# A change to a kernel

A Trainium2 kernel in raw Bass. Each change is traced through the code before it is run; then its result is given, and at the end why.

## The inputs

From the reference program:

~~~python
D_MODEL = 1024
BATCH = 1
SEQ = 256
DEPTH = 2
M_HEADS = 4
M_HEAD_DIM = 64
M_WIDTH = M_HEADS * M_HEAD_DIM
A_HEADS = 8
A_HEAD_DIM = 64
A_WIDTH = A_HEADS * A_HEAD_DIM
S_GROUPS = 16
S_GROUP_DIM = 16
S_WIDTH = S_GROUPS * S_GROUP_DIM
S_STATE = 64
D_MIX = M_WIDTH + A_WIDTH + S_WIDTH
CONV_K = 4
M_CHUNK = 64
MOBA_BLOCK = 256
MOBA_TOPK = 3
MOBA_QCHUNK = 32
ROPE_THETA = 500000.0
ROPE_DIM = A_HEAD_DIM // 4
N_GROUPS = 4
EXPERTS_PER_GROUP = 8
N_EXPERTS = N_GROUPS * EXPERTS_PER_GROUP
EXPERT_TOPK = 2
D_EXPERT = 512
DISPATCH_BLOCK = 128
EPS = 1e-6
COL_SIZES = [M_WIDTH, M_WIDTH, M_WIDTH, M_WIDTH, M_HEADS, M_HEADS,
             A_WIDTH, A_WIDTH, A_WIDTH,
             S_WIDTH]
D_IN = int(sum(COL_SIZES))
COL_SPLITS = [int(c) for c in np.cumsum(COL_SIZES)[:-1]]
kernel_name = "hymba_style_mlstm_moba_s5_hmoe"
F32 = jnp.float32
~~~

The reference program's inputs, by name, type and shape:

~~~text
x: float32 [1, 256, 1024]
norm1_g: float32 [2, 1024]
w_in: float32 [2, 1024, 2824]
m_bias_i: float32 [2, 4]
m_bias_f: float32 [2, 4]
m_conv_w: float32 [2, 4, 512]
m_conv_b: float32 [2, 512]
m_out_g: float32 [2, 4, 64]
a_q_g: float32 [2, 64]
a_k_g: float32 [2, 64]
a_out_g: float32 [2, 8, 64]
s_a_re: float32 [2, 16, 64]
s_a_im: float32 [2, 16, 64]
s_b_re: float32 [2, 16, 64, 16]
s_b_im: float32 [2, 16, 64, 16]
s_c_re: float32 [2, 16, 16, 64]
s_c_im: float32 [2, 16, 16, 64]
s_d: float32 [2, 16, 16]
s_log_dt: float32 [2, 16]
s_glu_w: float32 [2, 256, 256]
s_glu_b: float32 [2, 256]
s_out_g: float32 [2, 16, 16]
w_out: float32 [2, 1024, 1024]
norm2_g: float32 [2, 1024]
r_group_w: float32 [2, 1024, 4]
r_group_b: float32 [2, 4]
r_expert_w: float32 [2, 1024, 32]
r_expert_b: float32 [2, 32]
e_w_gate: float32 [2, 32, 1024, 512]
e_w_up: float32 [2, 32, 1024, 512]
e_w_down: float32 [2, 32, 512, 1024]
~~~

## The kernel

This version passes the check below. Parts that the changes do not touch are left out, as marked.

~~~python
from contextlib import ExitStack
import numpy as np
import concourse.bass as bass
from concourse import mybir
L = 2
T = 256
D = 1024
P = 128
NT = T // P
KD = D // P
DIN = 2824
MH, AH, HD = 4, 8, 64
SG, SH, SS = 16, 16, 64
ST = SG * SS // P
# ... lines 15 to 23 left out
TURN = 6.283185
ROUND = 12582912.0
# ... lines 26 to 32 left out
C_IDENT = 0
# ... lines 34 to 38 left out
C_T = 768
# ... lines 40 to 46 left out
NC = C_MHALF + 2
R_CW, R_CB, R_MG, R_AG, R_SG, R_SD, R_GB, R_LR, R_LI, R_DT = 0, 16, 20, 22, 26, 28, 30, 32, 40, 48
NR = 56
# ... lines 50 to 71 left out
def build(nc, out, consts, x, norm1_g, w_in, m_bias_i, m_bias_f, m_conv_w, m_conv_b, m_out_g, a_q_g, a_k_g, a_out_g,
          s_a_re, s_a_im, s_b_re, s_b_im, s_c_re, s_c_im, s_d, s_log_dt, s_glu_w, s_glu_b, s_out_g, w_out, norm2_g,
          r_group_w, r_group_b, r_expert_w, r_expert_b, e_w_gate, e_w_up, e_w_down):
    with ExitStack() as ctx:
        def sb(name, shape, dt=F32):
            return ctx.enter_context(nc.sbuf_tensor(name, shape, dt))
        def sem(name):
            return ctx.enter_context(nc.semaphore(name))
        ring = sb("ring", [P, 3, 8192])
        flat = ring[:, :, :].rearrange("p q n -> p (q n)")
        cst = sb("cst", [P, NC])
# ... lines 83 to 85 left out
        mixT = sb("mixT", [P, KD, T])
        rows = sb("rows", [R_DT, P])
        ldt = sb("ldt", [ST, 2 + P])
        pc = sb("pc", [P, NR])
# ... lines 90 to 95 left out
        qk = sb("qk", [P, NT, 2, 512])
        qkT = sb("qkT", [P, 2, 4, T])
        av = sb("av", [P, NT, 512])
        scr = sb("scr", [P, 1024])
        conv = sb("conv", [P, 4, T + 3])
        qkm = sb("qkm", [P, 4, T])
        vm = sb("vm", [P, NT, T])
        so = sb("so", [P, NT, T])
        tab = sb("tab", [P, 2, ST, T])
        uT = sb("uT", [P, 2, T])
        bT = sb("bT", [P, 4, P])
        cT = sb("cT", [P, 4, P])
# ... lines 108 to 110 left out
        before = sb("before", [1, 2])
        idx = sb("idx", [P, 2, NT, 8], U32)
        gain = av[:, :, :].rearrange("p a n -> p (a n)")
        bmat = bc[:, 0, :, :].rearrange("p r (i h) -> p r i h", h=SH)
# ... lines 115 to 117 left out
        rnd = mixT[:, 0:4, :]
        bu = xs[:, 0, :].rearrange("p (b c t) -> p b c t", b=2, c=2)
        zz = xs[:, 1, :].rearrange("p (b c t) -> p b c t", b=2, c=2)
# ... lines 121 to 134 left out
        PS = ctx.enter_context(nc.psum_tensor("PS", [P, 8, 512], F32))
        ident = cst[:, C_IDENT:C_IDENT + P]
        ones = cst[:, C_ONES:C_ONES + P]
        eps = cst[:, C_EPS:C_EPS + 1]
# ... lines 139 to 162 left out
        s_bb = sem("B_discrete")
        s_bTp = sem("B_turned")
        s_bT = sem("BT_ready")
        s_dt = sem("steps_exponent")
# ... lines 167 to 173 stand in the diff
        s_cvz = sem("conv_zeros")
        s_cy = sem("conv_done")
        s_ce = sem("conv_exp")
# ... lines 177 to 179 left out
        s_aq = sem("aqk_copied")
        s_av = sem("av_ready")
# ... lines 182 to 196 left out
        s_mixm = sem("m_mixed")
# ... lines 198 to 201 left out
        s_qT = sem("qkT_ready")
# ... lines 203 to 213 left out
        s_bup = sem("bu_product")
        s_bu = sem("bu_copied")
        s_wi = sem("w_im")
        s_zi = sem("z_scanned")
        s_xr = sem("state_re")
        s_xi = sem("state_im")
        s_y = sem("y_product")
# ... lines 221 to 260 left out
        def wait_product(eng, product, n):
            s, per, c = product
            eng.wait_ge(s, n * per + c)
# ... lines 264 to 266 left out
        mag, phih, phil, dtc, fr, fi, den, t0, t1 = (sc(8 + 8 * i) for i in range(9))
        emt = small[:, 80:88].rearrange("p (j h) -> p j h", j=NT)
        aT = small[:, 88:104].rearrange("p (j w h) -> p j w h", j=NT, w=2)
        mden = small[:, 104:112].rearrange("p (j h) -> p j h", j=NT)
# ... lines 271 to 314 left out
            return ap[bass.ds(l, 1)]
        block = ctx.enter_context(nc.Block())
        def wait_apart(eng, s, value):
# ... lines 318 to 323 stand in the diff
            h0 = (0, 4, 1, 5)[u - 2]
            return 1, T, range(h0, h0 + 3, 2)
        def load_small(eng, l):
            eng.dma_start(gain, at(norm1_g, l)[0:1, :].broadcast_to([P, D])).then_inc(s_gain[0], 16)
            n = 0
            def par(dst, src):
                nonlocal n
                n += 1
                eng.dma_start(dst, src).then_inc(s_par, 16)
            def row(r, src, k):
                par(rows[r:r + k, :], src)
            row(R_LR, at(s_a_re, l).rearrange("l (i a) s -> (l i) (a s)", a=2), ST)
            row(R_LI, at(s_a_im, l).rearrange("l (i a) s -> (l i) (a s)", a=2), ST)
# ... lines 337 to 339 left out
            row(R_MG, at(m_out_g, l).rearrange("l (c h) d -> (l c) (h d)", h=2), 2)
# ... lines 341 to 344 left out
            for r, (b, c) in enumerate(((s_b_re, s_c_re), (s_b_im, s_c_im))):
                par(bmat[:, r], at(b, l).rearrange("l (i a) s h -> (l a s) i h", a=2))
# ... lines 347 to 350 left out
            par(qkg[:, 0, :], at(a_q_g, l).broadcast_to([P, HD]))
            par(qkg[:, 1, :], at(a_k_g, l).broadcast_to([P, HD]))
            par(rw[:, :, 0:4], at(r_group_w, l).rearrange("l (p k) n -> (l p) k n", k=KD))
            par(rw[:, :, 4:36], at(r_expert_w, l).rearrange("l (p k) n -> (l p) k n", k=KD))
            par(rb[:, 0:4], at(r_group_b, l).broadcast_to([P, 4]))
# ... lines 356 to 358 left out
        def _(sp):
# ... lines 360 to 406 left out
            with sp.Fori(0, L - 1) as l:
                layer(l, False)
            layer(L - 1, True)
# ... lines 410 to 415 stand in the diff
            def rsqrt_rows(n):
                pool.wait_ge(s_ss, n + 1)
                pool.tensor_tensor(rs, ss, cst[:, C_MHALF:C_MHALF + 2], ALU.pow).then_inc(s_rs, 1)
# ... lines 419 to 448 stand in the diff
                    if i >= 2:
                        pool.wait_ge(s_xr, ST * l + (i - 1))
                    pool.tensor_tensor(ptmp[:, 0, :], tab[:, 0, i, :], bu[:, b, 1, :], ALU.mult)
                    pool.tensor_tensor(ptmp[:, 1, :], tab[:, 1, i, :], bu[:, b, 0, :], ALU.mult)
                    pool.drain()
                    pool.tensor_tensor(zz[:, b, 1, :], ptmp[:, 0, :], ptmp[:, 1, :], ALU.subtract).then_inc(s_wi, 1)
                    pool.drain()
                def turn_out(i):
                    b = i % 2
                    pool.wait_ge(s_zi, ST * l + (i + 1))
                    pool.tensor_tensor(ptmp[:, 0, :], tab[:, 1, i, :], zz[:, b, 0, :], ALU.mult)
                    pool.tensor_tensor(ptmp[:, 1, :], tab[:, 0, i, :], zz[:, b, 1, :], ALU.mult)
                    pool.drain()
                    pool.tensor_tensor(bu[:, b, 1, :], ptmp[:, 0, :], ptmp[:, 1, :], ALU.add).then_inc(s_xi, 1)
                    pool.drain()
                pool.wait_ge(s_tab, 2 * l + 1)
                turn_in(0)
                for i in range(ST):
                    if i + 1 == ST // 2:
                        pool.wait_ge(s_tab, 2 * l + 2)
                    if i + 1 < ST:
                        turn_in(i + 1)
                    turn_out(i)
                wait_apart(pool, s_pv, 6 * l + 6)
                pool.dma_start(gain, at(norm2_g, l)[0:1, :].broadcast_to([P, D])).then_inc(s_gain[1], 16)
                rsqrt_rows(2 * l + 1)
        @block.scalar
        def _(act):
            def slots(S, n):
                act.wait_ge(S.gath, n + 1)
                act.copy(xTe, PS[:, 0:2, :].rearrange("p b n -> p (b n)")).then_inc(S.xte, 1)
                wait_product(act, S.gate, n)
                act.activation(es, PS[:, 2, :], ACT.Exp, scale=-1.0).then_inc(S.eg, 1)
                act.wait_ge(S.hps, n + 1)
                act.copy(hTe, PS[:, 4, :]).then_inc(S.hte, 1)
                wait_product(act, S.down, n)
                act.copy(Y, PS[:, 6:8, :].rearrange("p b n -> p (b n)")).then_inc(S.ys, 1)
            def half_turned(n, j):
                for b in (1, 3):
                    act.wait_ge(s_xT, 8 * n + 4 * j + b + 1)
                    act.copy(hT[:, 2 * b:2 * b + 2, :].rearrange("p k t -> p (k t)"), PS[:, b, :]).then_inc(s_hTa, 1)
            act.dma_start(cst[:, :], consts).then_inc(s_cst, 16)
            act.dma_start(xres[:, :, :], x_v).then_inc(s_x, 16)
            act.wait_ge(s_cst, 16)
            with act.Fori(0, L) as l:
                half_turned(l, 0)
                act.wait_ge(s_pc, l + 1)
                act.activation(dtc, pc[:, R_DT:R_DT + ST], ACT.Exp).then_inc(s_dt, 1)
                act.wait_ge(s_lr, l + 1)
                act.activation(mag, t0, ACT.Exp).then_inc(s_mag, 1)
                act.wait_ge(s_pj, 12 * l + 1)
                act.copy(uT[:, :, :].rearrange("p a n -> p (a n)"), PS[:, 0, :]).then_inc(s_uT, 1)
                act.wait_ge(s_cvz, l + 1)
                for c in range(2):
                    act.wait_ge(s_pj, 12 * l + (3 + c))
                    act.copy(conv[:, 2 * c:2 * c + 2, 3:T + 3],
                             PS[:, 2 + c, :].rearrange("p (a t) -> p a t", a=2)).then_inc(s_cv, 1)
                act.wait_ge(s_cTp, l + 1)
                act.copy(cT[:, :, :].rearrange("p a n -> p (a n)"), PS[:, 5, :]).then_inc(s_cT, 1)
# ... lines 508 to 511 left out
                for j in range(NT):
                    act.wait_ge(s_pj, 12 * l + (5 + j))
                    act.copy(vm[:, j, :], PS[:, j, 0:256]).then_inc(s_vm, 1)
                    act.activation(so[:, j, :], PS[:, j, 256:512], ACT.Exp, scale=-1.0).then_inc(s_oe, 1)
                act.wait_ge(s_cy, l + 1)
                act.activation(scr[:, :], qkm[:, :, :].rearrange("p c t -> p (c t)"), ACT.Exp,
                               scale=-1.0).then_inc(s_ce, 1)
                for a in range(2):
# ... lines 520 to 525 stand in the diff
                    return act.activation(out_, out_, ACT.Exp, scale=-0.5)
                def copy_bu(i):
                    act.wait_ge(s_bup, ST * l + (i + 1))
                    if i >= 2:
                        act.wait_ge(s_y, ST * l + (i - 1))
# ... lines 531 to 536 stand in the diff
                        act.wait_ge(s_pm, MH * l + (h - 1))
                    act.activation(dec[:, h % 2, 0:256], PS[:, 4, 0:256], ACT.Exp, bias=aT[:, 0, 0, h:h + 1])
                    act.activation(dec[:, h % 2, 256:384], PS[:, 4, 256:384], ACT.Exp,
                                   bias=aT[:, 1, 0, h:h + 1]).then_inc(s_de, 1)
# ... lines 541 to 561 stand in the diff
                    if u >= 2:
                        act.wait_ge(s_pTp, 6 * l + (u - 1))
                    for i, h in enumerate(hs):
                        last = act.activation(prob[:, u % 2, w * i:w * i + w], PS[:, u % 2, w * i:w * i + w], ACT.Exp,
# ... lines 566 to 572 stand in the diff
                act.wait_ge(s_ge, l + 1)
                act.activation(scr[:, 512:1024], scr[:, 512:1024], ACT.Exp, scale=-1.5957691216057308).then_inc(s_gx, 1)
                act.wait_ge(s_glu, l + 1)
                for c in range(2):
                    last = act.activation(scr[:, 512 + T * c:512 + T * c + T], PS[:, 6, T * c:T * c + T], ACT.Exp,
                                          bias=ngb[:, c:c + 1], scale=-1.0)
                last.then_inc(s_glx, 1)
                act.wait_ge(s_ym, l + 1)
                act.activation(scr[:, 512:1024], PS[:, 7, :], ACT.Ln, bias=eps)
                act.drain()
                act.activation(scr[:, 512:1024], scr[:, 512:1024], ACT.Exp, scale=-0.5).then_inc(s_yr, 1)
# ... lines 584 to 596 left out
        def _(dve):
# ... lines 598 to 645 left out
            def bcast(ap, n):
                return ap.unsqueeze(len(ap.shape)).broadcast_to(list(ap.shape) + [n])
            dve.wait_ge(s_cst, 16)
            dve.wait_ge(s_x, 16)
            with dve.Fori(0, L) as l:
                dve.wait_ge(s_par, l * (16 * NPAR) + 16 * NPAR)
                V.tensor_copy(ldt[:, 2:2 + P].rearrange("i (a s) -> i a s", a=2),
                              ldt[:, 0:2].unsqueeze(2).broadcast_to([ST, 2, SS])).then_inc(s_dr, 1)
                norm_rows(2 * l, l, 0)
                dve.wait_ge(s_pcp, l + 1)
                V.tensor_copy(pc[:, :], PS[:, 4, 0:NR]).then_inc(s_pc, 1)
                V.drain()
                cm = scr[:, 0:512].rearrange("p (r c a s) -> p r c a s", r=2, c=2, a=2)
                msk = cst[:, C_CMASK:C_CMASK + P].rearrange("p (a s) -> p a s", a=2)
                for r, sign in enumerate((1.0, -1.0)):
                    for c in range(2):
                        last = V.scalar_tensor_tensor(cm[:, r, c], msk, sign,
                                                      cmat[:, r, c, :].unsqueeze(1).broadcast_to([P, 2, SS]),
                                                      ALU.mult, ALU.mult)
                last.then_inc(s_cm, 1)
                V.tensor_scalar(ngb, pc[:, R_GB:R_GB + 2], -1.0, None, ALU.mult)
                lr, li = pc[:, R_LR:R_LR + ST], pc[:, R_LI:R_LI + ST]
                dve.wait_ge(s_dt, l + 1)
                V.tensor_tensor(t0, lr, dtc, ALU.mult).then_inc(s_lr, 1)
                V.tensor_tensor(t1, li, dtc, ALU.mult)
                V.drain()
                V.tensor_scalar(t1, t1, 0.15915494309189535, None, ALU.mult)
                V.drain()
                V.tensor_scalar(phih, t1, ROUND, -ROUND, ALU.add, ALU.add)
                V.drain()
                V.tensor_tensor(t1, t1, phih, ALU.subtract)
                V.drain()
                V.tensor_scalar(phih, t1, GRID, -GRID, ALU.add, ALU.add)
                V.drain()
                V.tensor_tensor(phil, t1, phih, ALU.subtract).then_inc(s_phi, 1)
                dve.wait_ge(s_pj, 12 * l + 2)
                gf, gn, gl, gB, ga, gM = (gr[:, i, :] for i in range(6))
                V.tensor_scalar(gf, PS[0:MH, 1, 256:512], bi[:, 1:2], None, ALU.add)
# ... lines 684 to 689 stand in the diff
                    V.tensor_scalar(qkm[:, c, :], conv[:, c, 0:T], pc[:, R_CW + c:R_CW + c + 1],
                                    pc[:, R_CB + c:R_CB + c + 1], ALU.mult, ALU.add)
                for k in range(1, 4):
# ... lines 693 to 695 left out
                    for c in range(4):
                        last = V.scalar_tensor_tensor(qkm[:, c, :], conv[:, c, k:k + T],
                                                      pc[:, R_CW + 4 * k + c:R_CW + 4 * k + c + 1], qkm[:, c, :],
# ... lines 699 to 701 left out
                V.scalar_tensor_tensor(gf, gf, 0.0, gl, ALU.min, ALU.subtract)
                V.drain()
                V.tensor_tensor_scan(gB, cst[0:MH, C_ONES:C_ONES + 1].broadcast_to([MH, T]), gf, 0.0, ALU.mult, ALU.add)
                V.drain()
                V.tensor_tensor(ga, ga, gB, ALU.subtract)
# ... lines 707 to 709 left out
                V.scalar_tensor_tensor(gB, gB, -1.0, gM, ALU.mult, ALU.subtract)
                V.tensor_scalar(gM, gM, -1.0, None, ALU.mult).then_inc(s_gm, 1)
                dve.wait_ge(s_ce, l + 1)
                qf = qkm[:, :, :].rearrange("p c t -> p (c t)")
                V.tensor_scalar(scr[:, :], scr[:, :], 1.0, None, ALU.add)
                V.drain()
                V.reciprocal(scr[:, :], scr[:, :])
                V.drain()
                V.tensor_tensor(qf, qf, scr[:, :], ALU.mult).then_inc(s_qkm, 1)
                dve.wait_ge(s_oe, 2 * l + 2)
                sf = so[:, :, :].rearrange("p j n -> p (j n)")
                V.tensor_scalar(sf, sf, 1.0, None, ALU.add)
                V.drain()
# ... lines 723 to 728 stand in the diff
                        V.tensor_tensor(scr[:, 0:512], qk[:, j, a, :], qk[:, j, a, :], ALU.mult)
                        V.drain()
                        last = V.tensor_reduce(qss[:, j, a, :], scr[:, 0:512].rearrange("p (h d) -> p h d", h=AH), X,
# ... lines 732 to 737 stand in the diff
                        dve.wait_ge(s_qr, l + 1)
                    v = qk[:, j, a, :].rearrange("p (h d) -> p h d", h=AH)
                    V.tensor_tensor(v, v, bcast(qss[:, j, a, :], HD), ALU.mult)
                    V.drain()
                    V.tensor_tensor(v, v, qkg[:, a, :].unsqueeze(1).broadcast_to([P, AH, HD]), ALU.mult)
                    V.drain()
                    cs = cst[:, C_COS + 8 * j:C_COS + 8 * j + 8].unsqueeze(1).broadcast_to([P, AH, 8])
                    sn = cst[:, C_SIN + 8 * j:C_SIN + 8 * j + 8].unsqueeze(1).broadcast_to([P, AH, 8])
                    w = scr[:, 0:256].rearrange("p (n h d) -> p n h d", n=4, h=AH)
                    V.tensor_tensor(w[:, 0], v[:, :, 0:8], cs, ALU.mult)
                    V.tensor_tensor(w[:, 1], v[:, :, 8:16], sn, ALU.mult)
                    V.tensor_tensor(w[:, 2], v[:, :, 8:16], cs, ALU.mult)
                    V.tensor_tensor(w[:, 3], v[:, :, 0:8], sn, ALU.mult)
                    V.drain()
# ... lines 752 to 806 stand in the diff
                V.tensor_copy(mden, PS[:, 5, 384:392].rearrange("p (j h) -> p j h", j=NT))
                V.drain()
                V.scalar_tensor_tensor(mden, mden, -1.0, mden, ALU.mult, ALU.max)
                V.drain()
                V.tensor_tensor(mden, mden, emt, ALU.max)
                V.drain()
# ... lines 813 to 829 stand in the diff
                hf_ = qkm[:, 0:2, :].rearrange("p c n -> p (c n)")
                V.tensor_tensor(hf_, hf_, sf, ALU.mult).then_inc(s_hm, 1)
# ... lines 832 to 864 stand in the diff
                    dve.wait_ge(s_as, 6 * l + (u + 1))
                    V.tensor_reduce(m, PS[:, u % 2, :].rearrange("p (h k) -> p h k", k=w), X, ALU.max)
# ... lines 867 to 873 left out
                def heads(j):
                    dve.wait_ge(s_pv, 6 * l + (2 if j == 0 else 6))
                    dve.wait_ge(s_pr, 6 * l + (2 if j == 0 else 6))
                    V.reciprocal(ars[:, j, :], ars[:, j, :])
                    V.drain()
                    o = qk[:, j, 0, :].rearrange("p (h d) -> p h d", h=AH)
                    V.tensor_tensor(o, PS[:, 4 + j, :].rearrange("p (h d) -> p h d", h=AH), bcast(ars[:, j, :], HD), ALU.mult)
                    V.drain()
                    V.tensor_tensor(scr[:, 512:1024], qk[:, j, 0, :], qk[:, j, 0, :], ALU.mult)
                    V.drain()
                    V.tensor_reduce(oss[:, j, :], scr[:, 512:1024].rearrange("p (h d) -> p h d", h=AH), X,
# ... lines 885 to 920 stand in the diff
                    for i in range(2):
                        last = V.tensor_scalar(mixT[:, 2 + 2 * c + i, :], PS[:, 2 + c, T * i:T * i + T],
                                               pc[:, R_AG + 2 * c + i:R_AG + 2 * c + i + 1], None, ALU.mult)
                    last.then_inc(s_mixa, 1)
                dve.wait_ge(s_y, ST * l + ST)
                dve.wait_ge(s_xi, ST * l + ST)
                y_, e_ = scr[:, 0:512], scr[:, 512:1024]
                for c in range(2):
                    V.scalar_tensor_tensor(y_[:, T * c:T * c + T], uT[:, c, :], pc[:, R_SD + c:R_SD + c + 1],
# ... lines 930 to 939 left out
                V.reciprocal(e_, e_)
# ... lines 941 to 945 left out
                V.reciprocal(e_, e_)
# ... lines 947 to 973 left out
                V.tensor_tensor(pex, lg[:, :, 0:4], gmx[:, :, 0:1].broadcast_to([P, NT, 4]), ALU.subtract).then_inc(s_rg, 1)
# ... lines 975 to 987 left out
                V.tensor_tensor(dif, emx[:, :, 1:2], emx[:, :, 0:1], ALU.subtract).then_inc(s_rv, 1)
# ... lines 989 to 1057 left out
        def _(pe):
# ... lines 1059 to 1133 left out
            with pe.Fori(0, L) as l:
# ... lines 1135 to 1137 left out
                pe.transpose(PS[:, 4, R_DT:NR], ldt[:, 2:2 + P], ident[0:ST, 0:ST]).then_inc(s_pcp, 1)
# ... lines 1139 to 1182 left out
                def decay(h):
                    if h == 0:
                        pe.wait_ge(s_gT, l + 1)
                    else:
                        pe.wait_ge(s_de, MH * l + h)
                    for o, t0_, n in ((0, 0, T), (T, P, P)):
                        pe.matmul(PS[:, 4, o:o + n], cst[0:MH, C_SEL + P * h:C_SEL + P * h + P],
                                  gr[:, 5, t0_:t0_ + n], start=True, stop=False)
                        last = pe.matmul(PS[:, 4, o:o + P], mqk, ident, start=False, stop=True)
                    last.then_inc(s_dp, 1)
                def score(h):
                    r = slice(64 * (h % 2), 64 * (h % 2) + 64)
                    for o, s0, t0_, n in ((0, 0, 0, T), (T, P, P, P)):
                        last = pe.matmul(PS[:, 5, o:o + n], qkm[r, 2 + h // 2, s0:s0 + P], qkm[r, h // 2, t0_:t0_ + n],
                                         start=True, stop=True)
                    last.then_inc(s_sp, 1)
                def turn_b():
                    pe.wait_ge(s_bb, l + 1)
                    for i in range(4):
                        last = pe.transpose(PS[:, 6, P * i:P * i + P], scr[:, 512 + P * i:512 + P * i + P], ident)
                    last.then_inc(s_bTp, 1)
                def bu_product(i):
                    r = slice(32 * (i % 4), 32 * (i % 4) + 32)
                    if i == 0:
                        pe.wait_ge(s_bT, l + 1)
                    else:
                        pe.wait_ge(s_bu, ST * l + i)
                    for c in range(2):
                        last = pe.matmul(PS[:, 6, T * c:T * c + T], bT[r, 2 * c + i // 4, :], uT[r, i // 4, :],
                                         start=True, stop=True)
                    last.then_inc(s_bup, 1)
                def v_part(h):
# ... lines 1215 to 1217 left out
                    if h % 2 == 0:
                        pe.wait_ge(s_aq, 4 * l + (j + 1))
                    for k in range(4 * (h % 2), 4 * (h % 2) + 4):
                        last = pe.matmul(PS[:, 2 + j, :], hT[:, k, P * j:P * j + P], wchunk(5)[:, k, 0:512],
# ... lines 1222 to 1242 stand in the diff
                        pe.matmul(dst(1), pm[:, P:T], rhs(0), start=True, stop=False)
                        last = pe.matmul(dst(1), pm[:, T:T + P], rhs(1), start=False, stop=True)
# ... lines 1245 to 1257 stand in the diff
                                  qkT[r, 1, h // 2, 0:w], start=True, stop=False)
                        last = pe.matmul(PS[:, u % 2, w * i + w - P:w * i + w], ident, mqk, start=False, stop=True)
                    last.then_inc(s_as, 1)
# ... lines 1261 to 1288 stand in the diff
                        pe.wait_ge(s_pT, 6 * l + (u - 1))
                    for i in range(4):
                        last = pe.transpose(PS[:, 2 + u % 2, P * i:P * i + P], prob[:, u % 2, P * i:P * i + P], ident)
                    last.then_inc(s_pTp, 1)
                def values(u):
                    j, w, hs = unit(u)
                    pe.wait_ge(s_pT, 6 * l + (u + 1))
                    for i, h in enumerate(hs):
                        for k in range(w // P):
# ... lines 1298 to 1333 stand in the diff
                        for j in range(NT):
                            o = T * i + P * j
                            last = pe.transpose(PS[:, 2 + c, o:o + P], qk[:, j, 0, P * (2 * c + i):P * (2 * c + i) + P],
                                                ident)
                    last.then_inc(s_onT, 1)
                def out_part(j, ks):
                    for n2 in range(2):
                        for k in ks:
                            last = pe.matmul(PS[:, 2 * j + n2, :], mixT[:, k, P * j:P * j + P],
# ... lines 1343 to 1348 left out
                for co in range(2):
                    for ci in range(2):
                        last = pe.matmul(PS[:, 6, T * co:T * co + T], gluw[:, ci, P * co:P * co + P],
                                         scr[:, T * ci:T * ci + T], start=ci == 0, stop=ci == 1)
# ... lines 1353 to 1355 left out
                for c in range(2):
                    last = pe.matmul(PS[:, 7, T * c:T * c + T], cst[:, C_BLK:C_BLK + P], scr[:, 512 + T * c:512 + T * c + T],
# ... lines 1358 to 1376 left out
                pe.matmul(PS[0:1, 1, P:P + MAXU], euc, ident[:, 0:MAXU], start=True, stop=True).then_inc(s_eup, 1)
# ... lines 1378 to 1404 left out
~~~

## The check

Each version is built for the chip and then run in the instruction-level simulator with its race detector on. The run must end, and the outputs must be finite and agree with the reference within bounds. A version can fail by a data race, a semaphore race, a deadlock, NaN or inf, wrong values, a read of memory that it has not written, or a refusal by the build. The simulator fills memory that was never written with NaN and refuses most reads of bytes that still belong to an earlier tile.

## Change 1, to the kernel above

~~~diff
--- before.py
+++ after.py
@@ -167,7 +167,8 @@
         s_lr = sem("decay_exponents")
         s_mag = sem("decays_ready")
         s_phi = sem("turns_ready")
-        s_frac = sem("phases_ready")
+        s_fracv = sem("phases_by_vector")
+        s_frac = sem("phases_by_gpsimd")
         s_tab = sem("tables_ready")
         s_uT = sem("uT_ready")
         s_cv = sem("conv_filled")
@@ -318,6 +319,7 @@
             value = eng.to_reg(value)
             eng.wait_ge(s_cst, 16)
             eng.wait_ge(s, value)
+        QK_BANK = (1, 2, 3, 1)
         def unit(u):
             if u < 2:
                 return 0, P, range(u, AH, 2)
@@ -410,6 +412,28 @@
             sp.wait_ge(s_xf, L + 1)
             sp.dma_start(out_v, xres[:, :, :]).then_inc(s_out, 16)
             sp.wait_ge(s_out, 16)
+        def phases(eng, hf, tmp):
+            r = slice(4 * hf, 4 * hf + 4)
+            tt = cst[:, C_T:C_T + T].unsqueeze(1).broadcast_to([P, 4, T])
+            s, c = tab[:, 1, r, :], tab[:, 0, r, :]
+            eng.tensor_tensor(s, tt, phih[:, r].unsqueeze(2).broadcast_to([P, 4, T]), ALU.mult)
+            eng.drain()
+            eng.tensor_scalar(c, s, ROUND, -ROUND, ALU.add, ALU.add)
+            eng.drain()
+            eng.tensor_tensor(s, s, c, ALU.subtract)
+            eng.tensor_tensor(tmp, tt, phil[:, r].unsqueeze(2).broadcast_to([P, 4, T]), ALU.mult)
+            eng.drain()
+            eng.tensor_tensor(s, s, tmp, ALU.add)
+            eng.drain()
+            eng.tensor_scalar(c, s, ROUND, -ROUND, ALU.add, ALU.add)
+            eng.drain()
+            eng.tensor_tensor(s, s, c, ALU.subtract)
+            eng.drain()
+            eng.tensor_scalar(c, s, 0.25, None, ALU.add)
+            eng.drain()
+            eng.tensor_scalar(tmp, c, ROUND, -ROUND, ALU.add, ALU.add)
+            eng.drain()
+            return eng.tensor_tensor(c, c, tmp, ALU.subtract)
         @block.gpsimd
         def _(pool):
             pool.wait_ge(s_cst, 16)
@@ -419,30 +443,7 @@
             with pool.Fori(0, L) as l:
                 rsqrt_rows(2 * l)
                 pool.wait_ge(s_phi, l + 1)
-                for hf in range(2):
-                    r = slice(4 * hf, 4 * hf + 4)
-                    tt = cst[:, C_T:C_T + T].unsqueeze(1).broadcast_to([P, 4, T])
-                    s, c = tab[:, 1, r, :], tab[:, 0, r, :]
-                    if hf == 1:
-                        pool.wait_ge(s_frac, 2 * l + 1)
-                    pool.tensor_tensor(s, tt, phih[:, r].unsqueeze(2).broadcast_to([P, 4, T]), ALU.mult)
-                    pool.drain()
-                    pool.tensor_scalar(c, s, ROUND, -ROUND, ALU.add, ALU.add)
-                    pool.drain()
-                    pool.tensor_tensor(s, s, c, ALU.subtract)
-                    pool.tensor_tensor(rnd, tt, phil[:, r].unsqueeze(2).broadcast_to([P, 4, T]), ALU.mult)
-                    pool.drain()
-                    pool.tensor_tensor(s, s, rnd, ALU.add)
-                    pool.drain()
-                    pool.tensor_scalar(c, s, ROUND, -ROUND, ALU.add, ALU.add)
-                    pool.drain()
-                    pool.tensor_tensor(s, s, c, ALU.subtract)
-                    pool.drain()
-                    pool.tensor_scalar(c, s, 0.25, None, ALU.add)
-                    pool.drain()
-                    pool.tensor_scalar(rnd, c, ROUND, -ROUND, ALU.add, ALU.add)
-                    pool.drain()
-                    pool.tensor_tensor(c, c, rnd, ALU.subtract).then_inc(s_frac, 1)
+                phases(pool, 1, rnd).then_inc(s_frac, 1)
                 def turn_in(i):
                     b = i % 2
                     pool.wait_ge(s_bu, ST * l + (i + 1))
@@ -520,6 +521,12 @@
                     for j in range(NT):
                         act.wait_ge(s_pj, 12 * l + (7 + 2 * a + j))
                         act.copy(qk[:, j, a, :], PS[:, 2 * (1 - a) + j, :]).then_inc(s_aq, 1)
+                    if a == 0:
+                        for hf, ready in enumerate((s_fracv, s_frac)):
+                            r = slice(4 * hf, 4 * hf + 4)
+                            act.wait_ge(ready, l + 1)
+                            act.activation(tab[:, 0, r, :], tab[:, 0, r, :], ACT.Sin, scale=TURN)
+                            act.activation(tab[:, 1, r, :], tab[:, 1, r, :], ACT.Sin, scale=TURN).then_inc(s_tab, 1)
                 def rms(out_, in_, w):
                     act.activation(out_, in_, ACT.Ln, bias=eps, scale=1.0 / w)
                     act.drain()
@@ -531,6 +538,9 @@
                     act.copy(bu[:, i % 2, :, :].rearrange("p c t -> p (c t)"), PS[:, 6, :]).then_inc(s_bu, 1)
                 act.wait_ge(s_gT, l + 1)
                 act.activation(emt, aT[:, :, 1, :], ACT.Exp).then_inc(s_fl, 1)
+                act.wait_ge(s_bTp, l + 1)
+                act.copy(bT[:, :, :].rearrange("p a n -> p (a n)"), PS[:, 6, :]).then_inc(s_bT, 1)
+                copy_bu(0)
                 for h in range(MH):
                     act.wait_ge(s_dp, MH * l + (h + 1))
                     if h >= 2:
@@ -541,21 +551,13 @@
                     if h == 0:
                         act.wait_ge(s_qn, l + 1)
                         rms(qss, qss, HD).then_inc(s_qr, 1)
-                    if h == 1:
-                        for hf in range(2):
-                            r = slice(4 * hf, 4 * hf + 4)
-                            act.wait_ge(s_frac, 2 * l + (hf + 1))
-                            act.activation(tab[:, 0, r, :], tab[:, 0, r, :], ACT.Sin, scale=TURN)
-                            act.activation(tab[:, 1, r, :], tab[:, 1, r, :], ACT.Sin, scale=TURN).then_inc(s_tab, 1)
-                act.wait_ge(s_bTp, l + 1)
-                act.copy(bT[:, :, :].rearrange("p a n -> p (a n)"), PS[:, 6, :]).then_inc(s_bT, 1)
-                copy_bu(0)
+                    copy_bu(1 + h)
                 for j in range(NT):
                     act.wait_ge(s_pj, 12 * l + (11 + j))
                     act.copy(av[:, j, :], PS[:, 2 + j, :]).then_inc(s_av, 1)
-                copy_bu(1)
                 act.wait_ge(s_msq, l + 1)
                 rms(mss, mss, HD).then_inc(s_mrs, 1)
+                copy_bu(5)
                 for u in range(6):
                     j, w, hs = unit(u)
                     act.wait_ge(s_mx, 6 * l + (u + 1))
@@ -566,7 +568,8 @@
                                               bias=amx[:, j, h:h + 1], scale=0.125,
                                               accum_out=ars[:, j, h:h + 1])
                     last.then_inc(s_pr, 1)
-                    copy_bu(2 + u)
+                    if u in (1, 2):
+                        copy_bu(5 + u)
                 for j in range(NT):
                     act.wait_ge(s_osq, 2 * l + (j + 1))
                     rms(oss[:, j, :], oss[:, j, :], HD).then_inc(s_ors, 1)
@@ -684,6 +687,8 @@
                 V.tensor_scalar(ga, PS[0:MH, 1, 0:256], bi[:, 0:1], None, ALU.add)
                 V.drain()
                 V.scalar_tensor_tensor(gn, gf, -1.0, gf, ALU.mult, ALU.min).then_inc(s_gf, 1)
+                phases(V, 0, qkm[:, :, :]).then_inc(s_fracv, 1)
+                V.drain()
                 for c in range(4):
                     if c % 2 == 0:
                         dve.wait_ge(s_cv, 2 * l + (c // 2 + 1))
@@ -723,6 +728,69 @@
                 V.reciprocal(sf, sf)
                 dve.wait_ge(s_gTp, l + 1)
                 V.tensor_copy(aT.rearrange("p j w h -> p (j w h)"), PS[:, 4, 0:16]).then_inc(s_gT, 1)
+                va, vb = scr[:, 0:256], scr[:, 256:512]
+                def turn_in(i):
+                    b = i % 2
+                    dve.wait_ge(s_bu, ST * l + (i + 1))
+                    if i >= 2:
+                        dve.wait_ge(s_xi, ST * l + (i - 1))
+                    V.tensor_tensor(va, tab[:, 0, i, :], bu[:, b, 0, :], ALU.mult)
+                    V.tensor_tensor(vb, tab[:, 1, i, :], bu[:, b, 1, :], ALU.mult)
+                    V.drain()
+                    V.tensor_tensor(zz[:, b, 0, :], va, vb, ALU.add)
+                    V.drain()
+                    V.tensor_tensor_scan(zz[:, b, 0, :], mag[:, i:i + 1].broadcast_to([P, T]), zz[:, b, 0, :], 0.0,
+                                         ALU.mult, ALU.add)
+                def turn_out(i):
+                    b = i % 2
+                    dve.wait_ge(s_wi, ST * l + (i + 1))
+                    V.tensor_tensor_scan(zz[:, b, 1, :], mag[:, i:i + 1].broadcast_to([P, T]), zz[:, b, 1, :], 0.0,
+                                         ALU.mult, ALU.add).then_inc(s_zi, 1)
+                    V.drain()
+                    V.tensor_tensor(va, tab[:, 0, i, :], zz[:, b, 0, :], ALU.mult)
+                    V.tensor_tensor(vb, tab[:, 1, i, :], zz[:, b, 1, :], ALU.mult)
+                    V.drain()
+                    V.tensor_tensor(bu[:, b, 0, :], va, vb, ALU.subtract).then_inc(s_xr, 1)
+                    V.drain()
+                def discrete_b():
+                    dve.wait_ge(s_tab, 2 * l + 2)
+                    dve.wait_ge(s_mag, l + 1)
+                    are, aim = scr[:, 0:8], scr[:, 8:16]
+                    V.tensor_tensor(are, mag, tab[:, 0, :, 1], ALU.mult)
+                    V.tensor_tensor(aim, mag, tab[:, 1, :, 1], ALU.mult)
+                    V.tensor_tensor(den, lr, lr, ALU.mult)
+                    V.tensor_tensor(t1, li, li, ALU.mult)
+                    V.drain()
+                    V.tensor_scalar(are, are, -1.0, None, ALU.add)
+                    V.tensor_tensor(den, den, t1, ALU.add)
+                    V.drain()
+                    V.reciprocal(den, den)
+                    V.tensor_tensor(fr, are, lr, ALU.mult)
+                    V.tensor_tensor(fi, aim, lr, ALU.mult)
+                    V.tensor_tensor(t0, aim, li, ALU.mult)
+                    V.tensor_tensor(t1, are, li, ALU.mult)
+                    V.drain()
+                    V.tensor_tensor(fr, fr, t0, ALU.add)
+                    V.tensor_tensor(fi, fi, t1, ALU.subtract)
+                    V.drain()
+                    V.tensor_tensor(fr, fr, den, ALU.mult)
+                    V.tensor_tensor(fi, fi, den, ALU.mult)
+                    V.drain()
+                    bb = scr[:, 512:1024].rearrange("p (r i a h) -> p r i a h", r=2, i=ST, a=2)
+                    pp = scr[:, 0:512].rearrange("p (n i h) -> p n i h", n=4, i=ST)
+                    V.memset(scr[:, 512:1024], 0.0)
+                    V.tensor_tensor(pp[:, 0], bmat[:, 0], bcast(fr, SH), ALU.mult)
+                    V.tensor_tensor(pp[:, 1], bmat[:, 1], bcast(fi, SH), ALU.mult)
+                    V.tensor_tensor(pp[:, 2], bmat[:, 1], bcast(fr, SH), ALU.mult)
+                    V.tensor_tensor(pp[:, 3], bmat[:, 0], bcast(fi, SH), ALU.mult)
+                    V.drain()
+                    for a in range(2):
+                        r = slice(64 * a, 64 * a + 64)
+                        V.tensor_tensor(bb[r, 0, :, a, :], pp[r, 0], pp[r, 1], ALU.subtract)
+                        last = V.tensor_tensor(bb[r, 1, :, a, :], pp[r, 2], pp[r, 3], ALU.add)
+                    last.then_inc(s_bb, 1)
+                discrete_b()
+                V.drain()
                 for a in range(2):
                     for j in range(NT):
                         dve.wait_ge(s_aq, 4 * l + (2 * a + j + 1))
@@ -732,6 +800,7 @@
                                                ALU.add)
                         V.drain()
                 last.then_inc(s_qn, 1)
+                turn_in(0)
                 def rotated(n):
                     a, j = n // 2, n % 2
                     if n == 0:
@@ -752,55 +821,22 @@
                     V.tensor_tensor(v[:, :, 0:8], w[:, 0], w[:, 1], ALU.subtract)
                     V.tensor_tensor(v[:, :, 8:16], w[:, 2], w[:, 3], ALU.add).then_inc(s_qkn, 1)
                     V.drain()
-                def discrete_b():
-                    dve.wait_ge(s_tab, 2 * l + 2)
-                    dve.wait_ge(s_mag, l + 1)
-                    are, aim = scr[:, 0:8], scr[:, 8:16]
-                    V.tensor_tensor(are, mag, tab[:, 0, :, 1], ALU.mult)
-                    V.tensor_tensor(aim, mag, tab[:, 1, :, 1], ALU.mult)
-                    V.tensor_tensor(den, lr, lr, ALU.mult)
-                    V.tensor_tensor(t1, li, li, ALU.mult)
-                    V.drain()
-                    V.tensor_scalar(are, are, -1.0, None, ALU.add)
-                    V.tensor_tensor(den, den, t1, ALU.add)
-                    V.drain()
-                    V.reciprocal(den, den)
-                    V.tensor_tensor(fr, are, lr, ALU.mult)
-                    V.tensor_tensor(fi, aim, lr, ALU.mult)
-                    V.tensor_tensor(t0, aim, li, ALU.mult)
-                    V.tensor_tensor(t1, are, li, ALU.mult)
-                    V.drain()
-                    V.tensor_tensor(fr, fr, t0, ALU.add)
-                    V.tensor_tensor(fi, fi, t1, ALU.subtract)
-                    V.drain()
-                    V.tensor_tensor(fr, fr, den, ALU.mult)
-                    V.tensor_tensor(fi, fi, den, ALU.mult)
-                    V.drain()
-                    bb = scr[:, 512:1024].rearrange("p (r i a h) -> p r i a h", r=2, i=ST, a=2)
-                    pp = scr[:, 0:512].rearrange("p (n i h) -> p n i h", n=4, i=ST)
-                    V.memset(scr[:, 512:1024], 0.0)
-                    V.tensor_tensor(pp[:, 0], bmat[:, 0], bcast(fr, SH), ALU.mult)
-                    V.tensor_tensor(pp[:, 1], bmat[:, 1], bcast(fi, SH), ALU.mult)
-                    V.tensor_tensor(pp[:, 2], bmat[:, 1], bcast(fr, SH), ALU.mult)
-                    V.tensor_tensor(pp[:, 3], bmat[:, 0], bcast(fi, SH), ALU.mult)
-                    V.drain()
-                    for a in range(2):
-                        r = slice(64 * a, 64 * a + 64)
-                        V.tensor_tensor(bb[r, 0, :, a, :], pp[r, 0], pp[r, 1], ALU.subtract)
-                        last = V.tensor_tensor(bb[r, 1, :, a, :], pp[r, 2], pp[r, 3], ALU.add)
-                    last.then_inc(s_bb, 1)
                 for h in range(MH):
                     dve.wait_ge(s_de, MH * l + (h + 1))
                     dve.wait_ge(s_sp, MH * l + (h + 1))
                     if h >= 1:
                         dve.wait_ge(s_np, MH * l + h)
                     else:
-                        dve.wait_ge(s_frac, 2 * l + 2)
+                        dve.wait_ge(s_frac, l + 1)
                     V.scalar_tensor_tensor(pm, PS[:, 5, 0:384], 0.125, dec[:, h % 2, :], ALU.mult,
                                            ALU.mult).then_inc(s_pm, 1)
                     rotated(h)
-                    if h == 1:
-                        discrete_b()
+                    if h + 1 < MH:
+                        if h == 0:
+                            turn_in(1)
+                        turn_out(h)
+                        if h > 0:
+                            turn_in(h + 1)
                 dve.wait_ge(s_np, MH * l + MH)
                 V.memset(conv[:, :, 0:3], 0.0).then_inc(s_cvz, 1)
                 dve.wait_ge(s_fl, l + 1)
@@ -813,17 +849,19 @@
                 V.reciprocal(mden, mden)
                 V.drain()
                 hm = qkm[:, 0:2, :].rearrange("p c (h d) -> p c h d", h=MH)
-                V.tensor_tensor(hm, PS[:, 7, :].rearrange("p (j h d) -> p j h d", j=NT, h=MH), bcast(mden, HD), ALU.mult)
+                V.tensor_tensor(hm, PS[:, 0, :].rearrange("p (j h d) -> p j h d", j=NT, h=MH), bcast(mden, HD), ALU.mult)
                 V.drain()
                 V.tensor_tensor(scr[:, 0:512].rearrange("p (j h d) -> p j h d", j=NT, h=MH), hm, hm, ALU.mult)
                 V.drain()
                 V.tensor_reduce(mss, scr[:, 0:512].rearrange("p (j h d) -> p j h d", j=NT, h=MH), X,
                                 ALU.add).then_inc(s_msq, 1)
+                turn_out(3)
                 for n in range(4):
                     a, j = n // 2, n % 2
                     dve.wait_ge(s_qTp, 4 * l + (n + 1))
                     V.tensor_copy(qkT[:, a, :, P * j:P * j + P],
-                                  PS[:, n, :].rearrange("p (c t) -> p c t", c=4)).then_inc(s_qT, 1)
+                                  PS[:, QK_BANK[n], :].rearrange("p (c t) -> p c t", c=4)).then_inc(s_qT, 1)
+                turn_in(4)
                 dve.wait_ge(s_mrs, l + 1)
                 V.tensor_tensor(hm, hm, bcast(mss, HD), ALU.mult)
                 V.drain()
@@ -832,33 +870,9 @@
                 def mix_m():
                     dve.wait_ge(s_hmT, l + 1)
                     for c in range(2):
-                        last = V.tensor_scalar(mixT[:, c, :], PS[:, 7, T * c:T * c + T], pc[:, R_MG + c:R_MG + c + 1],
+                        last = V.tensor_scalar(mixT[:, c, :], PS[:, 0, T * c:T * c + T], pc[:, R_MG + c:R_MG + c + 1],
                                                None, ALU.mult)
                     last.then_inc(s_mixm, 1)
-                va, vb = scr[:, 0:256], scr[:, 256:512]
-                def turn_in(i):
-                    b = i % 2
-                    dve.wait_ge(s_bu, ST * l + (i + 1))
-                    if i >= 2:
-                        dve.wait_ge(s_xi, ST * l + (i - 1))
-                    V.tensor_tensor(va, tab[:, 0, i, :], bu[:, b, 0, :], ALU.mult)
-                    V.tensor_tensor(vb, tab[:, 1, i, :], bu[:, b, 1, :], ALU.mult)
-                    V.drain()
-                    V.tensor_tensor(zz[:, b, 0, :], va, vb, ALU.add)
-                    V.drain()
-                    V.tensor_tensor_scan(zz[:, b, 0, :], mag[:, i:i + 1].broadcast_to([P, T]), zz[:, b, 0, :], 0.0,
-                                         ALU.mult, ALU.add)
-                def turn_out(i):
-                    b = i % 2
-                    dve.wait_ge(s_wi, ST * l + (i + 1))
-                    V.tensor_tensor_scan(zz[:, b, 1, :], mag[:, i:i + 1].broadcast_to([P, T]), zz[:, b, 1, :], 0.0,
-                                         ALU.mult, ALU.add).then_inc(s_zi, 1)
-                    V.drain()
-                    V.tensor_tensor(va, tab[:, 0, i, :], zz[:, b, 0, :], ALU.mult)
-                    V.tensor_tensor(vb, tab[:, 1, i, :], zz[:, b, 1, :], ALU.mult)
-                    V.drain()
-                    V.tensor_tensor(bu[:, b, 0, :], va, vb, ALU.subtract).then_inc(s_xr, 1)
-                    V.drain()
                 def maxima(u):
                     j, w, hs = unit(u)
                     m = amx[:, j, hs.start:hs.stop:2]
@@ -885,36 +899,27 @@
                                     ALU.add).then_inc(s_osq, 1)
                     dve.wait_ge(s_ors, 2 * l + (j + 1))
                     V.tensor_tensor(o, o, bcast(oss[:, j, :], HD), ALU.mult).then_inc(s_on, 1)
-                turn_in(0)
-                turn_in(1)
+                turn_out(4)
+                mix_m()
                 maxima(0)
-                turn_out(0)
-                mix_m()
-                turn_out(1)
                 maxima(1)
-                turn_in(2)
+                turn_in(5)
                 turned(0)
-                turn_in(3)
-                turn_out(2)
+                turn_out(5)
                 turned(1)
-                turn_out(3)
                 maxima(2)
-                turn_in(4)
+                turn_in(6)
                 maxima(3)
-                turn_out(4)
+                turn_out(6)
                 turned(2)
-                turn_in(5)
+                turn_in(7)
                 maxima(4)
                 turned(3)
-                turn_out(5)
+                turn_out(7)
                 maxima(5)
                 turned(4)
                 turned(5)
-                turn_in(6)
                 heads(0)
-                turn_in(7)
-                turn_out(6)
-                turn_out(7)
                 heads(1)
                 for c in range(2):
                     dve.wait_ge(s_onT, 2 * l + (c + 1))
@@ -1222,21 +1227,32 @@
                                          start=k == 0, stop=k == KD - 1)
                     if h % 2 == 1:
                         last.then_inc(s_pj, 1)
+                def y_product(i):
+                    m = 32 * (i % 4)
+                    pe.wait_ge(s_xr, ST * l + (i + 1))
+                    pe.wait_ge(s_xi, ST * l + (i + 1))
+                    for c in range(2):
+                        last = pe.matmul(PS[m:m + 32, 7, T * (i // 4):T * (i // 4) + T], cT[:, 2 * c + i // 4, m:m + 32],
+                                         bu[:, i % 2, c, :], start=c == 0, stop=c == 1)
+                    last.then_inc(s_y, 1)
+                turn_b()
                 decay(0)
                 pe.wait_ge(s_qkm, l + 1)
                 pe.wait_ge(s_cT, l + 1)
                 score(0)
+                bu_product(0)
                 pe.wait_ge(s_vm, 2 * l + 2)
                 for h in range(MH):
                     if h + 1 < MH:
                         decay(h + 1)
                     v_part(h)
-                    if h == 2:
-                        turn_b()
-                    if h == 3:
-                        bu_product(0)
+                    if h >= 1:
+                        y_product(h - 1)
+                    bu_product(h + 1)
+                    if h == 0:
+                        pe.wait_ge(s_aq, 4 * l + 3)
                     pe.wait_ge(s_pm, MH * l + (h + 1))
-                    for dst, rhs in ((lambda j: PS[:, 7, T * j + HD * h:T * j + HD * h + HD],
+                    for dst, rhs in ((lambda j: PS[:, 0, T * j + HD * h:T * j + HD * h + HD],
                                       lambda s: vm[:, s, HD * h:HD * h + HD]),
                                      (lambda j: PS[:, 5, 384 + MH * j + h:385 + MH * j + h], lambda s: ones[:, 0:1])):
                         pe.matmul(dst(0), pm[:, 0:P], rhs(0), start=True, stop=True)
@@ -1245,13 +1261,13 @@
                     last.then_inc(s_np, 1)
                     if h + 1 < MH:
                         score(h + 1)
-                bu_product(1)
                 def scores(u):
                     j, w, hs = unit(u)
                     if u >= 2:
                         pe.wait_ge(s_pr, 6 * l + (u - 1))
                     else:
                         pe.wait_ge(s_qT, 4 * l + 4)
+                        pe.wait_ge(s_mixm, l + 1)
                     for i, h in enumerate(hs):
                         r = slice(64 * (h % 2), 64 * (h % 2) + 64)
                         pe.matmul(PS[:, u % 2, w * i:w * i + w], qkT[r, 0, h // 2, P * j:P * j + P],
@@ -1261,28 +1277,20 @@
                 for n in range(4):
                     a, j = n // 2, n % 2
                     pe.wait_ge(s_qkn, 4 * l + (n + 1))
-                    if n >= 2:
-                        pe.wait_ge(s_av, 2 * l + (n - 1))
+                    if n == 3:
+                        pe.wait_ge(s_qT, 4 * l + 1)
+                    elif n > 0:
+                        pe.wait_ge(s_av, 2 * l + n)
                     for c in range(4):
-                        last = pe.transpose(PS[:, n, P * c:P * c + P], qk[:, j, a, P * c:P * c + P], ident)
+                        last = pe.transpose(PS[:, QK_BANK[n], P * c:P * c + P], qk[:, j, a, P * c:P * c + P], ident)
                     last.then_inc(s_qTp, 1)
-                scores(0)
-                scores(1)
+                y_product(3)
+                bu_product(5)
                 pe.wait_ge(s_hm, l + 1)
                 for c in range(2):
                     for j in range(NT):
-                        last = pe.transpose(PS[:, 7, T * c + P * j:T * c + P * j + P], qkm[:, j, P * c:P * c + P], ident)
+                        last = pe.transpose(PS[:, 0, T * c + P * j:T * c + P * j + P], qkm[:, j, P * c:P * c + P], ident)
                 last.then_inc(s_hmT, 1)
-                def y_product(i):
-                    m = 32 * (i % 4)
-                    if i == 0:
-                        pe.wait_ge(s_mixm, l + 1)
-                    pe.wait_ge(s_xr, ST * l + (i + 1))
-                    pe.wait_ge(s_xi, ST * l + (i + 1))
-                    for c in range(2):
-                        last = pe.matmul(PS[m:m + 32, 7, T * (i // 4):T * (i // 4) + T], cT[:, 2 * c + i // 4, m:m + 32],
-                                         bu[:, i % 2, c, :], start=c == 0, stop=c == 1)
-                    last.then_inc(s_y, 1)
                 def turn_probs(u):
                     pe.wait_ge(s_pr, 6 * l + (u + 1))
                     if u >= 2:
@@ -1298,36 +1306,30 @@
                             last = pe.matmul(PS[:, 4 + j, HD * h:HD * h + HD], probT[:, u % 2, w * i + P * k:w * i + P * k + P],
                                              av[:, k, HD * h:HD * h + HD], start=k == 0, stop=k == w // P - 1)
                     last.then_inc(s_pv, 1)
-                y_product(0)
-                bu_product(2)
-                y_product(1)
-                bu_product(3)
+                scores(0)
+                scores(1)
+                y_product(4)
+                bu_product(6)
                 turn_probs(0)
                 values(0)
-                y_product(2)
-                bu_product(4)
+                y_product(5)
+                bu_product(7)
                 turn_probs(1)
                 values(1)
                 scores(2)
                 scores(3)
-                y_product(3)
-                bu_product(5)
+                y_product(6)
                 turn_probs(2)
                 values(2)
                 scores(4)
-                y_product(4)
-                bu_product(6)
                 turn_probs(3)
                 values(3)
                 scores(5)
-                y_product(5)
-                bu_product(7)
+                y_product(7)
                 turn_probs(4)
                 values(4)
                 turn_probs(5)
                 values(5)
-                y_product(6)
-                y_product(7)
                 pe.wait_ge(s_on, 2 * l + 2)
                 for c in range(2):
                     for i in range(2):
~~~

### Trace

1. Hunks in order.
- `s_frac` splits into `s_fracv` (vector) and `s_frac` (GpSimd), one increment per layer each.
- `QK_BANK = (1, 2, 3, 1)`.
- `phases(eng, hf, tmp)` factored out. Pool runs half 1 with `rnd`.
- Scalar: the Sin block moves behind the `a == 0` qk copies; `bT` copy and `copy_bu(0)` move before the head loop; `copy_bu(1 + h)` in the loop, `copy_bu(5)` after `mss`, 6 and 7 at u = 1, 2.
- Vector: `phases(V, 0, qkm)` before the conv; `turn_in`, `turn_out`, `discrete_b` move up; `turn_in/out` 0 to 4 interleave with the head loop; `hm` and `mix_m` read bank 0; the `qkT` copies read `QK_BANK[n]`.
- PE: `turn_b`, `bu_product`, `y_product` move earlier; numerator and `hm` transposes go from bank 7 to bank 0; `scores(0/1)` wait `s_mixm`; new waits on `s_aq`, `s_qT`, `s_av`.

2. Phases. Pool waits `s_phi`, then writes `tab[:, :, 4:8]` and `rnd` only. Vector wrote `phih` before drains. `phil` is followed by a `V.drain()` (after the `ga` line) before `phases`. `qkm` is [P, 4, T], the shape of `tmp`; the added `V.drain()` separates the last read of `tmp` from the conv write. Scalar waits `s_fracv`, `s_frac` at l+1; `s_tab` reaches 2l+1, 2l+2 as pool and `discrete_b` expect. Does scalar blocking at the Sin starve vector? `s_fracv` is raised right after `s_gf`, before any wait on later scalar work. The scalar producer of the gate logarithm `gl` is in lines left out (508 to 511), which precede the Sin block. Does `rnd` share bytes with `pm`? `dve.wait_ge(s_frac, l + 1)` at h = 0 keeps that order at the new count.

3. Head-loop deadlock check, l = 0. Vector: `s_gT`, `discrete_b` (`s_tab` 2, `s_bb`), qss (`s_aq` 4, `s_qn`), `turn_in(0)` needs `s_bu` 1. PE: `turn_b` needs `s_bb`; `decay(0)`; `score(0)`; `bu_product(0)` needs `s_bT`. Scalar: `s_bTp`, `s_bT`, `copy_bu(0)`. All met.
- h = 0: scalar `s_de` 1, `s_qr`, `copy_bu(1)` needs `s_bup` 2. PE `decay(1)`, `v_part(0)`, `bu_product(1)` needs `s_bu` 1. Vector `pm`, `turn_in(1)`, `turn_out(0)` needs `s_wi` 1 from pool `turn_in(0)`.
- h = 1: PE `decay(2)` needs `s_de` 2, which scalar raises after `copy_bu(1)`. `y_product(0)` needs `s_xr` 1 (vector h = 0) and `s_xi` 1 (pool `turn_out(0)`, after pool `turn_in(1)`, `s_bu` 2). `copy_bu(2)` gets `s_bup` 3, `s_y` 1. Vector `turn_in(2)` comes after `s_pm` 2.
- h = 2: scalar dec(2) needs `s_pm` 1. `y_product(1)` needs `s_xi` 2: pool `turn_in(2)` needs `s_bu` 3, raised in scalar h = 1.
- h = 3: `y_product(2)` needs `s_xr` 3 (vector h = 2) and pool `turn_in(3)` with `s_bu` 4 (scalar h = 2). `bu_product(4)`, `copy_bu(4)` with `s_y` 3. No cycle.

4. Tail. PE transposes need `s_av` 1, 2 (scalar after `copy_bu(4)`) and `s_qT` 1 at n = 3. Vector before the copies runs `turn_out(3)`, needing only `s_wi` 4. `y_product(3)`: `s_xi` 4 needs pool `turn_in(4)`, `s_bu` 5, met. `copy_bu(5)` follows `s_mrs`, so `s_hm` is not blocked. Vector `turn_out(4)`, `mix_m`, then `scores(0)`, `maxima(0)`. `y_product(4)` needs pool `turn_in(5)` (`s_bu` 6, `s_xr` 4). `copy_bu(6)` at u = 1 needs `s_bup` 7, `s_y` 5, both before `turn_probs(0)`. `y_product(5)` needs `s_xi` 6: pool `turn_in(6)` needs `s_bu` 7, raised at u = 1, independent of `y_product(5)`. `copy_bu(7)` at u = 2 needs `s_mx` 3: `maxima(2)` after `scores(2)`, after `bu_product(7)`. `y_product(6)` needs `s_bu` 8 by pool, available then. `maxima(4)` follows `turn_in(7)`; `y_product(7)` needs `turn_out(7)`, after `turned(3)`, issued by PE earlier. Counts are 8 per layer for each state semaphore.

5. PSUM banks. Bank 0: last earlier reader is the qk copy a = 1, j = 0 (`PS[:, 2 * (1 - a) + j]` = 0), increment 3; PE waits `s_aq` 4l+3 before the numerator. The `hm` transposes wait `s_hm`, after vector's read; `scores(0)` waits `s_mixm`. Bank 1: transpose n = 0 waits `s_qkn` 1, and vector waited `s_aq` 4 before; n = 3 waits `s_qT` 1; `scores(1)` waits `s_qT` 4. Banks 2, 3: `s_av` n. Bank 6: `bu_product(0)` waits `s_bT`; `bu_product(i)` waits `s_bu` i. Bank 7 now holds only `y_product`, two-matmul groups closed in turn; any earlier user within the layer is not printed. Each bank change has its wait.

6. `va`, `vb` are `scr[:, 0:512]` and now sit among other vector users of those bytes. The Trainium skill, "VectorE: DVE Perf Modes", says the automatic flush after a vector op is no data-visibility fence, and the code places `V.drain()` for this.
- `turn_in(0)` follows the qss loop, which ends in `V.drain()`.
- `turn_in` has two drains after its reads of `va`, so `rotated` writes `w` safely after it; `rotated` and `turn_out` end in drains.
- `discrete_b` writes `scr` after the `s_qkm` multiply, with a drain in the `sf` lines between; the added drain precedes the qss write over `pp`.
- The tail: `V.tensor_reduce(mss, scr[:, 0:512]..., X, ALU.add).then_inc(s_msq, 1)` is now followed by `turn_out(3)`: `wait_ge(s_wi)`, the scan on `zz`, `V.drain()`, then the write of `va`. The drain lies between, so the suspicion is closed.

7. `zz` and `bu` reuse. `turn_in` ends in an undrained scan of `zz[:, b, 0]`; its reader in `turn_out` follows a drain. `turn_in(i)` writes `zz[:, b, 0]` after `s_xi` i−1, pool's last read. Pool writes `zz[:, b, 1]` after `s_xr` i−1. Vector `turn_out(i)` overwrites `bu[:, b, 0]` after `s_wi` i+1; pool overwrites `bu[:, b, 1]` after `s_zi` i+1, raised after vector `turn_in(i)` with drains. `copy_bu(i)` waits `s_y` i−1.

8. Aliases of moved writes. `bu` and `zz` are views of `xs`, now written from `copy_bu(0)`; that follows the projections before `turn_b` through `s_bTp`. The normalised rows in `xs` are turned into `hT` before those projections; the transposing lines are left out. `ptmp`, `pm`, `dec`, `prob` are defined in lines left out. Pool's `turn_in/out` now run during the head loop, beside `pm` and `dec`, and `ptmp` may overlap one of them; nothing printed settles it. `scr[:, 512:1024]` as `bb`: PE reads it at `turn_b`, the next writer is `heads(0)`, far behind `s_bTp`. `bmat` shares `bc`, loaded under `s_par`. `t0` rewritten in `discrete_b` after `s_mag`. `mag` read by `turn_in(0)` after the same wait.

9. Neighbours on vector. `turn_in(4)` precedes `hm * mss` with drains. The final `hf_` multiply follows a drain; `turn_out(4)` touches other bytes. `pm` rewritten under `s_np` h. `mixT[:, 0:2]` written by `mix_m` after the last `pm` read (`s_np` 4 waited). `tensor_scalar` and `tensor_tensor` on SBUF fp32 are legal on vector.

10. Weighing. No printed cycle, count mismatch or unordered access turned up. The riskiest printed new access is the numerator into bank 0, closed by `pe.wait_ge(s_aq, 4 * l + 3)`, with `pe.wait_ge(s_mixm, l + 1)` closing its reuse. The remaining risk is a race through an unprinted alias of `ptmp` or `xs`. The forecast is a pass.

Verdict before the run: it passes the check (chance of passing: 66 in 100).

### Result

The version passed the check.

## Why change 1 passed

A near version failed with a data race:

~~~text
RaceCondition: Single-core race (core 0)
WRITE(scr) without proper synchronization with prior op READ(scr) which is DVE instruction #87, but this WRITE is only synchronized with DVE instructions through #86.
Prior Instruction I-1106 : DVE TensorTensor out=[dt.float32@scr_set+512:[[1024, 64], [32, 8], [1, 16]]] in=[dt.float32@scr_set:[[1024, 64], [1, 128]], dt.float32@scr_set+128:[[1024, 64], [1, 128]]] op=AluOpType.subtract 
Current Instruction I-1115 : DVE TensorTensor wait:S[aqk_copied]>=R[DVE_tmp_1112] out=[dt.float32@scr_set:[[1024, 128], [1, 512]]] in=[dt.float32@qk_set:[[2048, 128], [1, 512]], dt.float32@qk_set:[[2048, 128], [1, 512]]] op=AluOpType.mult 
~~~

From that version to this one:

~~~diff
--- before.py
+++ after.py
@@ -791,4 +791,5 @@
                     last.then_inc(s_bb, 1)
                 discrete_b()
+                V.drain()
                 for a in range(2):
                     for j in range(NT):
~~~

The change moves `discrete_b()` ahead of the loop that squares `qk`, and both use `scr[:, 0:512]` on the vector engine. `discrete_b` ends with four instructions that read `pp = scr[:, 0:512]`; its last inner drain stands before them. The next vector instruction is `V.tensor_tensor(scr[:, 0:512], qk[:, j, a, :], qk[:, j, a, :], ALU.mult)`, whose wait on `s_aq` does not order it against these reads. The `V.drain()` after `discrete_b()` is the line that holds.

The near version lacks that line. I-1106 reads `scr_set` and `scr_set+128` on 64 partitions with a subtract: `bb[r, 0, :, a, :]` from `pp[r, 0]`, `pp[r, 1]`. I-1115 waits on `aqk_copied` and writes 512 columns of `scr_set`: the squaring.

The reason comes from the message: here the write must be synchronized with the earlier read of the same bytes, even on one engine; the write was covered through #86 and the read is #87. The Trainium skill, "VectorE: DVE Perf Modes", measures the same-engine hazard for a read after a write; it does not report a write after a read, so harm on a chip is unclear (not run). In the original kernel the squaring loop ran before `discrete_b`, and the next printed write to those bytes was `w` in `rotated(2)`, behind two drains.

The trace in hindsight. The forecast was right. Step 6 decided it: "the added drain precedes the qss write over `pp`" names the line and the pair of the near version's message. Step 10 ranked bank 0 as riskiest instead; no run tests that ranking. Three statements are false as written, and none changes the forecast. Step 6 gives `turn_in` two drains after its reads of `va`; only one follows the add that reads `va` and `vb`, and the other stands before it. Step 5 says bank 7 holds only `y_product`; the printed matmul with `C_BLK` also writes `PS[:, 7, ...]` later in the layer. Step 1 puts `turn_in/out` 0 to 4 in the head loop; on vector `turn_in(0)` comes before it, and `turn_out(3)`, `turn_in(4)` and `turn_out(4)` come after it. Step 6 cites a page that measures read after write, while this pair is write after read. Steps 2, 5 and 8 rested partly on left-out lines (`gl`, any earlier user of bank 7, `xs`, `ptmp`, `pm`, `dec`). The pass settles those alias doubts for the simulator's detector only.

To carry over. When a block is moved within one engine's stream in raw Bass, compare its last reads of shared scratch with the first write of the instruction that now follows. The wait on `s_aq`, a semaphore raised by another engine, did not satisfy the race detector here; a `drain()` between them did.
